# A change to a kernel

A Trainium2 kernel in Tile. Each change is traced through the code before it is run; then its result is given, and at the end why.

## The inputs

From the reference program:

~~~python
D_MODEL = 2048
BATCH = 1
SEQ = 512
DEPTH = 1
HEAD_DIM = 64
MIX_WIDTH = D_MODEL
SWA_WIDTH = 3 * MIX_WIDTH // 8
SWA_HEADS = SWA_WIDTH // HEAD_DIM
SWA_KV_HEADS = SWA_HEADS // 3
SWA_GROUP = SWA_HEADS // SWA_KV_HEADS
WINDOW = 128
SWA_BLOCK = 128
REL_BUCKETS = 32
REL_MAX_DIST = 128
GLA_WIDTH = 3 * MIX_WIDTH // 8
GLA_HEADS = 4
GLA_DV = GLA_WIDTH // GLA_HEADS
GLA_DK = GLA_DV // 2
GLA_LOWRANK = 16
GLA_CHUNK = 64
GATE_NORMALIZER = 16.0
GATE_LOG_MIN = -1.0
SB_WIDTH = MIX_WIDTH - SWA_WIDTH - GLA_WIDTH
SB_HEADS = SB_WIDTH // HEAD_DIM
SB_BLOCK = 128
D_FF = 4 * D_MODEL
RMS_EPS = 1e-6
NEG_INF = -1e30
PROJ_SIZES = (
    SWA_WIDTH, SWA_KV_HEADS * HEAD_DIM, SWA_KV_HEADS * HEAD_DIM,
    GLA_HEADS * GLA_DK, GLA_HEADS * GLA_DK, GLA_WIDTH, GLA_WIDTH, GLA_LOWRANK,
    SB_WIDTH, SB_WIDTH, SB_WIDTH,
)
PROJ_WIDTH = sum(PROJ_SIZES)
kernel_name = 'hybrid_swa_gla_stickbreak_block'
_drawn_inputs = setup_inputs
def setup_inputs(seed: int = 0) -> dict:
    key = jax.random.key(seed)
    ks = jax.random.split(key, 15)
    f32 = jnp.float32
    def nrm(k, shape, scale):
        return jax.random.normal(k, shape, f32) * scale
    def gain(k, shape):
        return 1.0 + 0.05 * jax.random.normal(k, shape, f32)
    return {
        'x': nrm(ks[0], (BATCH, SEQ, D_MODEL), 1.0),
        'norm_mix': gain(ks[1], (DEPTH, D_MODEL)),
        'w_in': nrm(ks[2], (DEPTH, D_MODEL, PROJ_WIDTH), D_MODEL ** -0.5),
        'swa_sinks': nrm(ks[3], (DEPTH, SWA_HEADS), 0.5),
        'rel_bias': nrm(ks[4], (REL_BUCKETS, SWA_HEADS), 0.5),
        'gla_gate_w': nrm(ks[5], (DEPTH, GLA_LOWRANK, GLA_HEADS * GLA_DK), GLA_LOWRANK ** -0.5),
        'gla_gate_b': nrm(ks[6], (DEPTH, GLA_HEADS * GLA_DK), 0.1),
        'gla_norm': gain(ks[7], (DEPTH, GLA_DV)),
        'swa_out_norm': gain(ks[8], (DEPTH, SWA_WIDTH)),
        'sb_out_norm': gain(ks[9], (DEPTH, SB_WIDTH)),
        'w_out': nrm(ks[10], (DEPTH, MIX_WIDTH, D_MODEL), MIX_WIDTH ** -0.5),
        'norm_mlp': gain(ks[11], (DEPTH, D_MODEL)),
        'w_mlp_in': nrm(ks[12], (DEPTH, D_MODEL, D_FF), D_MODEL ** -0.5),
        'w_mlp_out': nrm(ks[13], (DEPTH, D_FF, D_MODEL), D_FF ** -0.5),
        'norm_final': gain(ks[14], (D_MODEL,)),
    }
def setup_inputs(seed=0):
    import zlib
    import numpy as np
    out = dict(_drawn_inputs(seed))
    spreads = {}
    factors = {'swa_sinks': 5.782,
     'gla_gate_b': 4.081,
     'gla_norm': 10.212,
     'sb_out_norm': 7.697,
     'swa_out_norm': 4.263,
     'norm_mlp': 2.99}
    for name, (base, spread) in spreads.items():
        noise = np.random.default_rng([zlib.crc32(name.encode()), seed]).standard_normal(out[name].shape)
        drawn = base * np.exp(spread * noise) if base else spread * noise
        out[name] = __import__('jax').numpy.asarray(drawn.astype(out[name].dtype))
    for name, factor in factors.items():
        out[name] = (out[name] * factor).astype(out[name].dtype)
    return out
~~~

## The kernel

This version passes the check below.

~~~python
import math
from contextlib import ExitStack, nullcontext
import numpy as np
import concourse.bass as bass
import concourse.tile as tile
from concourse import mybir
from concourse._compat import with_exitstack
F32 = mybir.dt.float32
F32R = mybir.dt.float32r
BF16 = mybir.dt.bfloat16
I32 = mybir.dt.int32
AF = mybir.ActivationFunctionType
ALU = mybir.AluOpType
AX = mybir.AxisListType
P = 128
SEQ = 512
NT = SEQ // P
DM = 2048
DFF = 8192
HD = 64
SWA_H = 12
SWA_KV = 4
GLA_H = 4
DK = 96
DV = 192
LR = 16
SB_H = 8
EPS = 1e-6
NEG = -1e30
O_AQ, O_AK, O_AV = 0, 768, 1024
O_BQ, O_BK, O_BV, O_BR, O_LR = 1280, 1664, 2048, 2816, 3584
O_CQ, O_CK, O_CV = 3600, 4112, 4624
def host_constants():
    f = np.float32
    c = np.zeros((P, 4 * P + 2), f)
    i = np.arange(P)
    same = (i[:, None] // 64) == (i[None, :] // 64)
    c[:, 0:P] = np.eye(P, dtype=f)
    c[:, P : 2 * P] = ((i[:, None] <= i[None, :]) & same).astype(f)
    c[:, 2 * P : 3 * P] = ((i[:, None] > i[None, :]) & same).astype(f)
    c[:, 3 * P] = i < 64
    c[:, 3 * P + 1] = i >= 64
    c[:, 3 * P + 2 :] = np.where(i[None, :] >= i[:, None], f(NEG), f(0))
    dist = 255 - np.arange(384)
    inside = (dist >= 0) & (dist < 128)
    d = np.clip(dist, 0, 127)
    ratio = np.log(np.maximum(d, 1).astype(f) / f(16)) / f(math.log(128 / 16))
    large = np.minimum(16 + (ratio * f(16)).astype(np.int32), 31)
    bucket = np.where(d < 16, d, large)
    oh = np.zeros((33, 384), f)
    oh[bucket[inside], np.nonzero(inside)[0]] = 1
    oh[32] = np.where(inside, f(0), f(NEG))
    return c, oh
@with_exitstack
def trunk(ctx, tc, x, norm_mix, w_in, sinks, rel_bias, gate_w, gate_b, gla_norm,
          swa_norm, sb_norm, w_out, norm_mlp, w1, w2, norm_final, hconst, honehot, out):
    nc = tc.nc
    V, S, G, T = nc.vector, nc.scalar, nc.gpsimd, nc.tensor
    S.preload_act_table_set("natural_log_exp_and_others")
    cst = ctx.enter_context(tc.tile_pool(name="cst", bufs=1))
    wp = ctx.enter_context(tc.tile_pool(name="wp", bufs=2))
    tp4 = ctx.enter_context(tc.tile_pool(name="tp4", bufs=4))
    sm = ctx.enter_context(tc.tile_pool(name="sm", bufs=4))
    dp = ctx.enter_context(tc.tile_pool(name="dp", bufs=1, space=bass.MemoryType.DRAM))
    pg = ctx.enter_context(tc.tile_pool(name="pg", bufs=4, space=bass.MemoryType.PSUM))
    pz = ctx.enter_context(tc.tile_pool(name="pz", bufs=4, space=bass.MemoryType.PSUM))
    def bcast(src, n, parts=P):
        return src.rearrange("(o n) -> o n", o=1).broadcast_to([parts, n])
    ident = cst.tile([P, P], F32, name="ident")
    nc.sync.dma_start(ident, hconst[:, 0:P])
    mhalf = cst.tile([P, 4], F32, name="mhalf")
    V.memset(mhalf, -0.5)
    def rsqrt_mean(ss, n, width):
        v = sm.tile([P, n], F32, tag=f"v{n}", name="v")
        V.tensor_scalar(out=v, in0=ss, scalar1=1.0 / width, scalar2=EPS, op0=ALU.mult, op1=ALU.add)
        r = sm.tile([P, n], F32, tag=f"r{n}", name="r")
        G.tensor_tensor(out=r, in0=v, in1=mhalf[:, :n], op=ALU.pow)
        return r
    def split_psum(ps_ap, hi_ap, lo_ap):
        S.activation(hi_ap, ps_ap, AF.Copy)
        V.tensor_tensor(out=lo_ap, in0=ps_ap, in1=hi_ap.bitcast(F32), op=ALU.subtract)
    def weights(segs, first=True):
        parts = []
        with tc.high_priority() if first else nullcontext():
            raw = wp.tile([P, 4, 512], F32, tag="raw", name="raw", bufs=2)
            c = 0
            for ap in segs:
                w = ap.shape[1]
                nc.sync.dma_start(raw[:, :, c : c + w], ap.rearrange("(k p) n -> p k n", p=P))
                c += w
            for half in range(2):
                part = raw[:, 2 * half : 2 * half + 2]
                hi = wp.tile([P, 2, 512], F32R, tag="whi", name="whi", bufs=3)
                lo = wp.tile([P, 2, 512], F32R, tag="wlo", name="wlo", bufs=3)
                S.activation(hi, part, AF.Copy)
                V.tensor_tensor(out=lo, in0=part, in1=hi.bitcast(F32), op=ALU.subtract)
                parts.append((hi, lo))
        return parts
    def products(ps, stat, mov, first, last):
        (sh, sl), (mh, ml) = stat, mov
        T.matmul(ps, lhsT=sh, rhs=mh, start=first, stop=False)
        T.matmul(ps, lhsT=sh, rhs=ml, start=False, stop=False)
        T.matmul(ps, lhsT=sl, rhs=mh, start=False, stop=last)
    def gemm_block(groups, acts, orient, evac, ahead=None):
        banks = []
        ng = len(groups)
        for gi, segs in enumerate(groups):
            wt = ahead(gi) if ahead else weights(segs)
            ah, al = acts[gi]
            for j in range(4):
                if gi == 0:
                    banks.append(pg.tile([P, 512], F32, tag="acc", name="acc"))
                js = slice(j * P, (j + 1) * P)
                for k in range(4):
                    wh, wl = wt[k // 2]
                    kk = k % 2
                    first = gi == 0 and k == 0
                    last = gi == ng - 1 and k == 3
                    if orient == "A":
                        products(banks[j], (ah[:, k, js], al[:, k, js]), (wh[:, kk], wl[:, kk]), first, last)
                    else:
                        products(banks[j], (wh[:, kk, js], wl[:, kk, js]), (ah[:, k], al[:, k]), first, last)
                if gi == ng - 1:
                    evac(j, banks[j])
    ph1 = ExitStack()
    hp = ph1.enter_context(tc.tile_pool(name="hp", bufs=4, side="right"))
    p0 = ph1.enter_context(tc.tile_pool(name="p0", bufs=1))
    ps = ph1.enter_context(tc.tile_pool(name="ps", bufs=1))
    p1 = ph1.enter_context(tc.tile_pool(name="p1", bufs=1))
    def new_h(name):
        return (hp.tile([P, 4, 512], F32R, tag="hh", name=name + "h"),
                hp.tile([P, 4, 512], F32R, tag="hl", name=name + "l"))
    def t4k(name, shape):
        return tp4.tile(list(shape), F32, tag="t", name=name)
    def sa(name, shape=(P, 512), dt=F32):
        return ps.tile(list(shape), dt, tag="sa", name=name, bufs=6)
    def sb(name, shape=(P, 384), dt=F32):
        return p0.tile(list(shape), dt, tag="sb", name=name, bufs=6)
    def own(tag, bufs, name, shape=(P, 512), dt=F32):
        pool = ps if tag in ("raw2", "qkh", "v", "bias") else p0 if tag in ("bqk", "bv", "ob") else p1
        return pool.tile(list(shape), dt, tag=tag, name=name, bufs=bufs)
    def raw2(name):
        return own("raw2", 3, name)
    def qkh(name, shape=(P, 512), dt=F32):
        return own("qkh", 6, name, shape, dt)
    def stage(name):
        return own("stage", 3, name)
    def values(name):
        return own("v", 2, name, (P, NT, HD))
    def junk():
        return tp4.tile([P, 512], BF16, tag="junk", name="junk", bufs=2)
    def kgroups(cols):
        return [[w_in[g * 512 : (g + 1) * 512, a:b] for a, b in cols] for g in range(4)]
    gT = cst.tile([P, 16], F32, name="gT")
    nc.sync.dma_start(gT, norm_mix)
    hT = [new_h(f"hT{q}") for q in range(4)]
    ssq = sm.tile([P, NT, 4], F32, tag="ssq", name="ssq")
    cv_groups = kgroups([(O_CV, O_CV + 512)])
    cv_weights = {}
    for q in range(4):
        xs = []
        for t in range(NT):
            xt = [raw2] * 3 + [qkh] * 6 + [stage] * 3 + [sa] * 4
            xt = xt[4 * q + t]("xt")
            nc.sync.dma_start(xt, x[t * P : (t + 1) * P, q * 512 : (q + 1) * 512])
            xs.append(xt)
        if q < 2:
            cv_weights[q] = weights(cv_groups[q], False)
        for a in range(4):
            tp = pz.tile([P, 512], F32, tag="z", name="tp")
            for t in range(NT):
                T.transpose(out=tp[:, t * P : (t + 1) * P], in_=xs[t][:, a * P : (a + 1) * P], identity=ident)
            g = gT[:, 4 * q + a : 4 * q + a + 1]
            S.activation(hT[q][0][:, a], tp, AF.Copy, scale=g)
            V.scalar_tensor_tensor(out=hT[q][1][:, a], in0=tp, scalar=g, in1=hT[q][0][:, a].bitcast(F32),
                                   op0=ALU.mult, op1=ALU.subtract)
        for t in range(NT):
            S.activation(junk(), xs[t], AF.Square, accum_out=ssq[:, t, q : q + 1])
    ss4 = sm.tile([P, NT], F32, tag="ss4", name="ss4")
    V.reduce_sum(ss4, ssq, axis=AX.X)
    rt = cst.tile([P, NT], F32, name="rt")
    V.tensor_copy(rt, rsqrt_mean(ss4, NT, DM))
    R = p1.tile([P, SEQ], F32, name="R")
    ones = p1.tile([P, P], F32, name="ones")
    V.memset(ones, 1.0)
    def spread_rows():
        rp_ = pz.tile([P, 512], F32, tag="z", name="rps")
        for t in range(NT):
            diag = sb("diag", (P, P))
            V.tensor_scalar_mul(diag, ident, rt[:, t : t + 1])
            T.matmul(rp_[:, t * P : (t + 1) * P], lhsT=ones, rhs=diag, start=True, stop=True)
        V.tensor_copy(R, rp_)
    dmix = {k: dp.tile([SEQ, w], F32, name=f"dmix{k}") for k, w in ((1536, 512), (0, 512), (512, 256), (768, 256), (1024, 512))}
    ev = [0]
    def scale_out(dst, src, scale):
        ev[0] += 1
        if ev[0] % 2:
            S.activation(dst, src, AF.Copy, scale=scale)
        else:
            V.tensor_scalar_mul(dst, src, scale)
    def copy_out(dst, src):
        ev[0] += 1
        if ev[0] % 2:
            S.copy(dst, src)
        else:
            V.tensor_copy(dst, src)
    def ev_rows(dst):
        def f(j, ps):
            tl = stage("rows")
            scale_out(tl, ps, rt[:, j : j + 1])
            nc.sync.dma_start(dst(j), tl)
        return f
    def ev_cols(dst):
        def f(j, ps):
            tl = stage("cols")
            V.tensor_tensor(out=tl, in0=ps, in1=R, op=ALU.mult)
            nc.sync.dma_start(dst[j], tl)
        return f
    def pipeline(items, stages, between=None):
        state = [dict() for _ in items]
        for step in range(len(items) + len(stages) - 1):
            if between and step in between:
                between[step]()
            for si in range(len(stages) - 1, -1, -1):
                k = step - si
                if 0 <= k < len(items):
                    stages[si](state[k], *items[k])
    QS = HD ** -0.5
    dcv = dp.tile([SEQ, 512], F32, name="dcv")
    dcq, dck = ([dp.tile([P, SEQ], F32, name=f"{n}{j}") for j in range(4)] for n in ("dcq", "dck"))
    def cv_ahead(gi):
        return cv_weights[gi] if gi in cv_weights else weights(cv_groups[gi])
    gemm_block(cv_groups, hT, "A", ev_rows(lambda j: dcv[j * P : (j + 1) * P]), cv_ahead)
    spread_rows()
    con = p1.tile([P, 2 * P + 2], F32, name="con")
    nc.sync.dma_start(con, hconst[:, P : 3 * P + 2])
    tri = con[:, 0:P]
    later = con[:, P : 2 * P]
    ind = con[:, 2 * P : 2 * P + 2]
    negf = sb("negf", (P, P))
    nc.sync.dma_start(negf, hconst[:, 3 * P + 2 :])
    identb = p0.tile([P, P], BF16, name="identb")
    negb = p0.tile([P, P], BF16, name="negb")
    V.tensor_copy(identb, ident)
    V.tensor_copy(negb, negf)
    sinkb = ps.tile([P, SWA_H], F32, name="sinkb")
    nc.sync.dma_start(sinkb, bcast(sinks, SWA_H))
    ggla = p1.tile([P, DV], F32, name="ggla")
    nc.sync.dma_start(ggla, bcast(gla_norm, DV))
    gw2 = p1.tile([33, 384], F32, name="gw2")
    nc.sync.dma_start(gw2[0:16], gate_w)
    nc.sync.dma_start(gw2[16:32], gate_w)
    nc.sync.dma_start(gw2[32:33], gate_b.rearrange("(o n) -> o n", o=1))
    rb = p1.tile([33, SWA_H], F32, name="rb")
    nc.sync.dma_start(rb[0:32], rel_bias)
    V.memset(rb[32:33], 1.0)
    oh = sa("oh", (33, 384))
    nc.sync.dma_start(oh, honehot)
    bps = pz.tile([P, 512], F32, tag="z", name="bps")
    T.matmul(bps[:SWA_H, :384], lhsT=rb, rhs=oh, start=True, stop=True)
    bv_sb = sa("bv_sb", (SWA_H, 384))
    V.tensor_copy(bv_sb, bps[:SWA_H, :384])
    bdram = dp.tile([SWA_H, P, 384], F32, name="bdram")
    nc.sync.dma_start(bdram, bv_sb.rearrange("h (o c) -> h o c", o=1).broadcast_to([SWA_H, P, 384]))
    gemm_block(kgroups([(O_CQ, O_CQ + 512)]), hT, "W", ev_cols(dcq))
    gemm_block(kgroups([(O_CK, O_CK + 512)]), hT, "W", ev_cols(dck))
    def twice(src):
        raw = raw2("raw2")
        for u in range(2):
            nc.sync.dma_start(raw[u * HD : (u + 1) * HD], src)
        return raw
    def split_q(raw):
        qh = qkh("qh", dt=F32R)
        S.activation(qh, raw, AF.Copy, scale=QS)
        hi = slice(HD, P)
        V.scalar_tensor_tensor(out=qh[hi], in0=raw[hi], scalar=QS, in1=qh[hi].bitcast(F32),
                               op0=ALU.mult, op1=ALU.subtract)
        return qh
    def split_k(raw):
        kh = qkh("kh", dt=F32R)
        kl = qkh("kl", (HD, 512), F32R)
        S.activation(kh, raw, AF.Copy)
        V.tensor_tensor(out=kl, in0=raw[:HD], in1=kh[:HD].bitcast(F32), op=ALU.subtract)
        return kh, kl
    def qk(z, qh, qs, k, ks, last=True):
        kh, kl = k
        T.matmul(z, lhsT=qh[:, qs], rhs=kh[:, ks], start=True, stop=False, skip_group_check=True)
        T.matmul(z, lhsT=qh[:HD, qs], rhs=kl[:, ks], start=False, stop=last, skip_group_check=True)
    hd, oC = {}, {}
    oc = [t4k("oc", (P, 2, 512)) for _ in range(2)]
    def sb_load(st, h, i):
        if i == 0:
            rows = slice(h % 2 * HD, h % 2 * HD + HD)
            v = values("cv")
            hd[h] = [twice(dcq[h // 2][rows]), twice(dck[h // 2][rows]), v]
            nc.sync.dma_start(v, dcv[:, h * HD : (h + 1) * HD].rearrange("(j p) d -> p j d", p=P))
    def sb_split(st, h, i):
        if i == 0:
            q, k, v = hd[h]
            hd[h] = split_q(q), split_k(k), v
    def sb_logits(st, h, i):
        n = (i + 1) * P
        m = max(n, 256)
        z = st["z"] = pz.tile([P, 512], F32, tag="z", name="z")
        qh, k, _ = hd[h]
        qk(z[:, :m], qh, slice(i * P, n), k, slice(0, m), False)
        T.matmul(z[:, i * P : n], lhsT=identb, rhs=negb, start=False, stop=True, skip_group_check=True)
        e = st["e"] = sa("e")
        S.activation(e[:, :n], z[:, :n], AF.Abs)
        S.activation(e[:, :n], e[:, :n], AF.Exp, scale=-1.0)
        S.activation(e[:, :n], e[:, :n], AF.Ln, bias=1.0)
    def sb_weights(st, h, i):
        n = (i + 1) * P
        z, e = st["z"], st["e"]
        V.scalar_tensor_tensor(out=e[:, :n], in0=z[:, :n], scalar=0.0, in1=e[:, :n], op0=ALU.max, op1=ALU.add)
        c = st["c"] = sa("c")
        rev = slice(n - 1, None, -1)
        V.tensor_tensor_scan(out=c[:, rev], data0=e[:, rev], data1=e[:, rev],
                             initial=0.0, op0=ALU.add, op1=ALU.bypass)
        V.tensor_tensor(out=c[:, :n], in0=z[:, :n], in1=c[:, :n], op=ALU.subtract)
        S.activation(c[:, :n], c[:, :n], AF.Exp)
    def sb_transpose(st, h, i):
        n = (i + 1) * P
        tp = pz.tile([P, 512], F32, tag="z", name="wtp")
        for j in range(i + 1):
            T.transpose(out=tp[:, j * P : (j + 1) * P], in_=st["c"][:, j * P : (j + 1) * P], identity=ident)
        wT = st["wT"] = sa("wT")
        copy_out(wT[:, :n], tp[:, :n])
    def sb_values(st, h, i):
        u = h % 2
        if i == 0 and u == 0:
            oC[h // 2] = pz.tile([P, 512], F32, tag="z", name="oC")
        o = oC[h // 2]
        c = i * P + u * HD
        for j in range(i + 1):
            T.matmul(o[:, c : c + HD], lhsT=st["wT"][:, j * P : (j + 1) * P], rhs=hd[h][2][:, j],
                     start=(i == 0 and u == 0 and j == 0), stop=(i == NT - 1 and u == 1 and j == i),
                     skip_group_check=True)
        if u == 1 and i == NT - 1:
            for a in range(2):
                copy_out(oc[a][:, :, h // 2 * P : (h // 2 + 1) * P],
                         o[:, a * 256 : (a + 1) * 256].rearrange("p (i c) -> p i c", i=2))
    pipeline([(h, i) for h in range(SB_H) for i in range(NT)],
             [sb_load, sb_split, sb_logits, sb_weights, sb_transpose, sb_values])
    gsb = sa("gsb")
    nc.sync.dma_start(gsb, bcast(sb_norm, 512))
    ss = sm.tile([P, NT], F32, tag="ss4", name="ss4")
    for i in range(NT):
        S.activation(junk(), oc[i // 2][:, i % 2], AF.Square, accum_out=ss[:, i : i + 1])
    r = rsqrt_mean(ss, NT, 512)
    for i in range(NT):
        o = oc[i // 2][:, i % 2]
        V.scalar_tensor_tensor(out=o, in0=o, scalar=r[:, i : i + 1], in1=gsb, op0=ALU.mult, op1=ALU.mult)
        nc.sync.dma_start(dmix[1536][i * P : (i + 1) * P], o)
    dsil = [dp.tile([P, 768], F32, name=f"dsil{t}") for t in range(NT)]
    dav = dp.tile([SEQ, 256], F32, name="dav")
    def silu_rows(j, ps, c0):
        n = ps.shape[1]
        b, e = own("bqk", 3, "br", (P, 384))[:, :n], own("bv", 3, "sil", (P, 384))[:, :n]
        V.tensor_scalar_mul(b, ps, rt[:, j : j + 1])
        S.activation(e, b, AF.Abs)
        S.activation(e, e, AF.Exp, scale=-1.0)
        S.activation(e, e, AF.Ln, bias=1.0)
        V.scalar_tensor_tensor(out=e, in0=b, scalar=0.0, in1=e, op0=ALU.min, op1=ALU.subtract)
        S.activation(e, e, AF.Exp)
        V.tensor_tensor(out=e, in0=b, in1=e, op=ALU.mult)
        nc.sync.dma_start(dsil[j][:, c0 : c0 + n], e)
    def ev_avr(j, ps):
        a = own("avst", 1, "av", (P, 256))
        S.activation(a, ps[:, :256], AF.Copy, scale=rt[:, j : j + 1])
        nc.sync.dma_start(dav[j * P : (j + 1) * P], a)
        silu_rows(j, ps[:, 256:], 0)
    gemm_block(kgroups([(O_AV, O_AV + 256), (O_BR, O_BR + 256)]), hT, "A", ev_avr)
    def ev_br(j, ps):
        for u in range(2):
            silu_rows(j, ps[:, u * 256 : (u + 1) * 256], 256 + u * 256)
    gemm_block(kgroups([(O_BR + 256, O_BR + 768)]), hT, "A", ev_br)
    lraw = sa("lraw", (P, 16, LR))
    nc.sync.dma_start(lraw, w_in[:, O_LR : O_LR + LR].rearrange("(k p) n -> p k n", p=P))
    lsp = sa("lsp", (P, 16, 2 * LR), F32R)
    S.activation(lsp[:, :, 0:LR], lraw, AF.Copy)
    V.tensor_tensor(out=lsp[:, :, LR:], in0=lraw, in1=lsp[:, :, 0:LR].bitcast(F32), op=ALU.subtract)
    lps = pz.tile([P, 512], F32, tag="z", name="lps")
    for k in range(16):
        ah, al = hT[k // 4]
        T.matmul(lps[: 2 * LR], lhsT=lsp[:, k], rhs=ah[:, k % 4], start=(k == 0), stop=False)
        T.matmul(lps[: 2 * LR], lhsT=lsp[:, k], rhs=al[:, k % 4], start=False, stop=(k == 15))
    blr = p1.tile([33, 512], F32, tag="blr", name="blr")
    V.memset(blr[32:33], 1.0)
    V.tensor_tensor(out=blr[0:32], in0=lps[0:32], in1=R[0:32], op=ALU.mult)
    dbc = [[dp.tile([P, 512], F32, name=f"dbc{i}{t}") for t in range(NT)] for i in range(3)]
    def b_block(i):
        gemm_block(kgroups([(O_BQ + i * 512, O_BQ + (i + 1) * 512)]), hT, "A", ev_rows(lambda j: dbc[i][j]))
    b_block(0)
    b_block(1)
    def b_rows(tag, name, t, c0):
        tl = own(tag, 3, name, (P, 384))
        a = 0
        while a < 384:
            i, c = divmod(c0 + a, 512)
            n = min(384 - a, 512 - c)
            nc.sync.dma_start(tl[:, a : a + n], dbc[i][t][:, c : c + n])
            a += n
        return tl
    trim = tri.bitcast(I32).rearrange("p (o q) -> p o q", o=1).broadcast_to([P, 4, P])
    gst = [None]
    def gl_load(st, t):
        st["bq"], st["bk"] = b_rows("bqk", "bq", t, 0), b_rows("bqk", "bk", t, 384)
    def gl_gates(st, t):
        ts = slice(t * P, (t + 1) * P)
        zp = pz.tile([P, 512], F32, tag="z", name="gate")
        T.matmul(zp[:, :384], lhsT=blr[:, ts], rhs=gw2, start=True, stop=True)
        g = sb("g")
        S.activation(g, zp[:, :384], AF.Abs)
        S.activation(g, g, AF.Exp, scale=-1.0)
        S.activation(g, g, AF.Ln, bias=1.0)
        V.scalar_tensor_tensor(out=g, in0=zp[:, :384], scalar=0.0, in1=g, op0=ALU.min, op1=ALU.subtract)
        V.tensor_scalar(out=g, in0=g, scalar1=1.0 / 16.0, scalar2=-1.0, op0=ALU.mult, op1=ALU.max)
        bp = pz.tile([P, 512], F32, tag="z", name="bcum")
        T.matmul(bp[:, :384], lhsT=tri, rhs=g, start=True, stop=True)
        qd, ki, ke = st["qd"], st["ki"], st["ke"] = sb("qd"), sb("ki"), sb("ke")
        S.activation(qd, bp[:, :384], AF.Exp)
        S.activation(ki, bp[:, :384], AF.Exp, scale=-1.0)
        V.scalar_tensor_tensor(out=qd, in0=st["bq"], scalar=DK ** -0.5, in1=qd, op0=ALU.mult, op1=ALU.mult)
        G.tensor_tensor(out=ki, in0=st["bk"], in1=ki, op=ALU.mult)
        lp = pz.tile([P, 512], F32, tag="z", name="blater")
        T.matmul(lp[:, :384], lhsT=later, rhs=g, start=True, stop=True)
        for h in range(GLA_H):
            T.matmul(lp[:DK, 384 + 2 * h : 386 + 2 * h], lhsT=g[:, h * DK : (h + 1) * DK], rhs=ind, start=True, stop=True)
        S.activation(ke, lp[:, :384], AF.Exp)
        dec = st["dec"] = sm.tile([P, 8], F32, tag="dec", name="dec")
        S.activation(dec[:DK], lp[:DK, 384:392], AF.Exp)
        G.tensor_tensor(out=ke, in0=st["bk"], in1=ke, op=ALU.mult)
    def gl_scores(st, t):
        if t:
            load_v(st, t)
        for nm in ("qd", "ki"):
            tp = pz.tile([P, 512], F32, tag="z", name="gtp")
            for h in range(GLA_H):
                T.transpose(out=tp[:DK, h * P : (h + 1) * P], in_=st[nm][:, h * DK : (h + 1) * DK], identity=ident)
            dT = st[nm + "T"] = t4k("dT", (P, 512))
            copy_out(dT[:DK], tp[:DK])
        sp = pz.tile([P, 512], F32, tag="z", name="sp")
        for h in range(GLA_H):
            hs = slice(h * P, (h + 1) * P)
            T.matmul(sp[:, hs], lhsT=st["kiT"][:DK, hs], rhs=st["qdT"][:DK, hs], start=True, stop=True)
        sc = st["sc"] = sa("sc")
        G.memset(sc, 0.0)
        V.copy_predicated(sc.rearrange("p (h q) -> p h q", q=P), trim, sp.rearrange("p (h q) -> p h q", q=P))
    def load_v(st, t):
        st["bv"] = b_rows("bv", "bva", t, 768), b_rows("bv", "bvb", t, 1152)
    def gl_values(st, t):
        if t == 0:
            load_v(st, t)
        prev = []
        ke, dec, qdT, sc = (st[n] for n in ("ke", "dec", "qdT", "sc"))
        for c in range(2):
            state = gst[0]
            prev.append(state)
            if t == NT - 1 and c == 1:
                break
            cs = slice(c * 64, c * 64 + 64)
            new = tp4.tile([DK, 768], F32, tag="t1", name="st", bufs=2)
            for pr, vt in enumerate(st["bv"]):
                dsp = pz.tile([P, 512], F32, tag="z", name="dsp")
                for u in range(2):
                    h = 2 * pr + u
                    us = slice(u * DV, (u + 1) * DV)
                    T.matmul(dsp[:DK, us], lhsT=ke[cs, h * DK : (h + 1) * DK], rhs=vt[cs, us], start=True, stop=True)
                for u in range(2):
                    h = 2 * pr + u
                    hv = slice(h * DV, (h + 1) * DV)
                    us = slice(u * DV, (u + 1) * DV)
                    if state is None:
                        V.tensor_copy(new[:, hv], dsp[:DK, us])
                    else:
                        V.scalar_tensor_tensor(out=new[:, hv], in0=state[:, hv], scalar=dec[:DK, 2 * h + c : 2 * h + c + 1],
                                               in1=dsp[:DK, us], op0=ALU.mult, op1=ALU.add)
            gst[0] = new
        ssb = sm.tile([P, GLA_H], F32, tag="ssb", name="ssb")
        ob = []
        for pr, vt in enumerate(st["bv"]):
            o = pz.tile([P, 512], F32, tag="z", name="oB")
            for u in range(2):
                h = 2 * pr + u
                us = slice(u * DV, (u + 1) * DV)
                hv = slice(h * DV, (h + 1) * DV)
                T.matmul(o[:, us], lhsT=sc[:, h * P : (h + 1) * P], rhs=vt[:, us], start=(u == 0), stop=False,
                         skip_group_check=True)
                for c in range(2):
                    if prev[c] is not None:
                        cs = slice(c * 64, c * 64 + 64)
                        T.matmul(o[cs, us], lhsT=qdT[:DK, h * P + c * 64 : h * P + c * 64 + 64], rhs=prev[c][:, hv],
                                 start=False, stop=(u == 1 and c == 1), skip_group_check=True)
            for u in range(2):
                h = 2 * pr + u
                S.activation(junk()[:, :DV], o[:, u * DV : (u + 1) * DV], AF.Square, accum_out=ssb[:, h : h + 1])
            obp = own("ob", 3, "ob", (P, 384))
            V.tensor_copy(obp, o[:, :384])
            ob.append(obp)
        st["ob"], st["r"] = ob, rsqrt_mean(ssb, GLA_H, DV)
        st["sil"] = own("gsil", 1, "sil", (P, 768))
        nc.sync.dma_start(st["sil"], dsil[t])
    def gl_out(st, t):
        ts = slice(t * P, (t + 1) * P)
        for h in range(GLA_H):
            a = st["ob"][h // 2][:, h % 2 * DV : h % 2 * DV + DV]
            V.scalar_tensor_tensor(out=a, in0=a, scalar=st["r"][:, h : h + 1], in1=ggla, op0=ALU.mult, op1=ALU.mult)
        for pr in range(2):
            a = st["ob"][pr]
            G.tensor_tensor(out=a, in0=a, in1=st["sil"][:, pr * 384 : (pr + 1) * 384], op=ALU.mult)
        nc.sync.dma_start(dmix[768][ts], st["ob"][0][:, :256])
        nc.sync.dma_start(dmix[1024][ts, :128], st["ob"][0][:, 256:])
        nc.sync.dma_start(dmix[1024][ts, 128:], st["ob"][1])
    pipeline([(t,) for t in range(NT)], [gl_load, gl_gates, gl_scores, gl_values, gl_out],
             {3: lambda: b_block(2)})
    daqk = [[dp.tile([P, SEQ], F32, name=f"daqk{half}{j}") for j in range(4)] for half in range(2)]
    def aqk_block(half):
        gemm_block(kgroups([(O_AQ + 384 * half, O_AQ + 384 * half + 384), (O_AK + 128 * half, O_AK + 128 * half + 128)]),
                   hT, "W", ev_cols(daqk[half]))
    aqk_block(0)
    oa = [t4k("oa", (P, 768)) for _ in range(NT)]
    kv, qb, sw, oA = {}, {}, {}, {}
    def sw_load(st, h, ip):
        if ip:
            return
        g = h // 3
        blk = daqk[h // 6]
        if h % 3 == 0:
            v = values("av")
            kv[g] = [twice(blk[3][g % 2 * HD : (g % 2 + 1) * HD]), v]
            nc.sync.dma_start(v, dav[:, g * HD : (g + 1) * HD].rearrange("(j p) d -> p j d", p=P))
        bias = own("bias", 2, "bias", (P, 256))
        bsrc = bdram[h]
        nc.sync.dma_start(bias, bass.AP(bsrc.tensor, bsrc.offset + P - 1, [[383, P], [1, 256]]))
        qb[h] = [twice(blk[h % 6 // 2][h % 2 * HD : (h % 2 + 1) * HD]), bias]
    def sw_split(st, h, ip):
        if ip:
            return
        g = h // 3
        if h % 3 == 0:
            kv[g][0] = split_k(kv[g][0])
        qb[h][0] = split_q(qb[h][0])
    def sw_logits(st, h, ip):
        if h % 2 == 0 and ip == 0:
            sw[h // 2] = [sm.tile([P, NT, 2], F32, tag=n, name=n, bufs=3) for n in ("mx", "nm", "den")]
        mx, nm, den = sw[h // 2]
        qh, bias = qb[h]
        z = pz.tile([P, 512], F32, tag="z", name="z")
        L = st["L"] = sa("L")
        for u in range(2):
            i = 2 * ip + u
            k0 = max(i - 1, 0) * P
            qk(z[:, u * 256 : (u + 1) * 256], qh, slice(i * P, (i + 1) * P), kv[h // 3][0], slice(k0, k0 + 256))
        for u in range(2):
            i = 2 * ip + u
            n = 256 if i else P
            us = slice(u * 256, u * 256 + n)
            V.tensor_tensor_reduce(out=L[:, us], in0=z[:, us], in1=bias[:, 256 - n :], scale=1.0,
                                   scalar=sinkb[:, h : h + 1], op0=ALU.add, op1=ALU.max,
                                   accum_out=mx[:, i, h % 2 : h % 2 + 1])
        ii = slice(2 * ip, 2 * ip + 2)
        V.tensor_scalar_mul(nm[:, ii, h % 2], mx[:, ii, h % 2], -1.0)
    def sw_probs(st, h, ip):
        mx, nm, den = sw[h // 2]
        hu = slice(h % 2, h % 2 + 1)
        for u in range(2):
            i = 2 * ip + u
            us = slice(u * 256, u * 256 + (256 if i else P))
            S.activation(st["L"][:, us], st["L"][:, us], AF.Exp, bias=nm[:, i, hu], accum_out=den[:, i, hu])
    def sw_transpose(st, h, ip):
        pool, tag = (pz, "z") if h < 7 else (pg, "acc")
        tp = pool.tile([P, 512], F32, tag=tag, name="ptp")
        pT = st["pT"] = sa("pT")
        for u in range(2):
            for j in range(2 if ip + u else 1):
                s = u * 256 + j * P
                T.transpose(out=tp[:, s : s + P], in_=st["L"][:, s : s + P], identity=ident)
        if ip:
            copy_out(pT, tp)
        else:
            copy_out(pT[:, :P], tp[:, :P])
            copy_out(pT[:, 256:], tp[:, 256:])
    def sw_values(st, h, ip):
        hu, hq = h % 2, h // 2
        if hu == 0 and ip == 0:
            oA[hq] = pz.tile([P, 512], F32, tag="z", name="oA")
        o = oA[hq]
        v = kv[h // 3][1]
        for u in range(2):
            i = 2 * ip + u
            c = i * P + hu * HD
            for j in range(2 if i else 1):
                s = u * 256 + j * P
                T.matmul(o[:, c : c + HD], lhsT=st["pT"][:, s : s + P], rhs=v[:, max(i - 1, 0) + j],
                         start=(hu == 0 and i == 0 and j == 0), stop=(hu == 1 and i == NT - 1 and j == 1),
                         skip_group_check=True)
        if hu == 0 or ip == 0:
            return
        mx, nm, den = sw[hq]
        es = sm.tile([P, NT, 2], F32, tag="es", name="es")
        pair = sinkb[:, h - 1 : h + 1].rearrange("p (o a) -> p o a", o=1).broadcast_to([P, NT, 2])
        V.tensor_tensor(out=es, in0=pair, in1=mx, op=ALU.subtract)
        S.activation(es, es, AF.Exp)
        V.tensor_tensor(out=es, in0=es, in1=den, op=ALU.add)
        V.reciprocal(es, es)
        for i in range(NT):
            V.tensor_tensor(out=oa[i][:, hq * P : (hq + 1) * P].rearrange("p (a d) -> p a d", a=2),
                            in0=o[:, i * P : (i + 1) * P].rearrange("p (a d) -> p a d", a=2),
                            in1=es[:, i].rearrange("p (a o) -> p a o", o=1).broadcast_to([P, 2, HD]), op=ALU.mult)
    pipeline([(h, ip) for h in range(SWA_H) for ip in range(2)],
             [sw_load, sw_split, sw_logits, sw_probs, sw_transpose, sw_values],
             {12: lambda: aqk_block(1)})
    gswa = [sa("gswa", (P, 384)) for _ in range(2)]
    for c in range(2):
        nc.sync.dma_start(gswa[c], bcast(swa_norm[c * 384 : (c + 1) * 384], 384))
    ss = sm.tile([P, NT, 2], F32, tag="ss8", name="ss8")
    for i in range(NT):
        for c in range(2):
            S.activation(junk()[:, :384], oa[i][:, c * 384 : (c + 1) * 384], AF.Square, accum_out=ss[:, i, c : c + 1])
    ssr = sm.tile([P, NT], F32, tag="ss4", name="ss4")
    V.reduce_sum(ssr, ss, axis=AX.X)
    r = rsqrt_mean(ssr, NT, 768)
    for i in range(NT):
        for c in range(2):
            o = oa[i][:, c * 384 : (c + 1) * 384]
            V.scalar_tensor_tensor(out=o, in0=o, scalar=r[:, i : i + 1], in1=gswa[c], op0=ALU.mult, op1=ALU.mult)
        nc.sync.dma_start(dmix[0][i * P : (i + 1) * P], oa[i][:, :512])
        nc.sync.dma_start(dmix[512][i * P : (i + 1) * P], oa[i][:, 512:])
    ph1.close()
    s1 = ctx.enter_context(tc.tile_pool(name="s1", bufs=16, side="right", reuse_waits="tile"))
    s2 = ctx.enter_context(tc.tile_pool(name="s2", bufs=14, side="right", reuse_waits="tile"))
    rp = ctx.enter_context(tc.tile_pool(name="rp", bufs=2, reuse_waits="tile"))
    def slot(pool, name, shape, dt=F32):
        return pool.tile(list(shape), dt, tag="s", name=name)
    nbank = [0]
    def bank(name):
        ring = [(pg, "acc")] * 4 + [(pz, "z")] * 4
        pool, tag = ring[nbank[0] % 8]
        nbank[0] += 1
        return pool.tile([P, 512], F32, tag=tag, name=name)
    def add(out_, a, b, eng=G):
        eng.tensor_tensor(out=out_, in0=a, in1=b, op=ALU.add)
    def sub(out_, a, b, eng=G):
        eng.tensor_tensor(out=out_, in0=a, in1=b, op=ALU.subtract)
    ORDER = ("A11", "S1", "S2", "A12", "S3", "S4", "A22")
    ORDER0 = ("A11", "A12", "S1", "S2", "S4", "S3", "A22")
    def t_operands(quad, order):
        b11, b12, b21, b22 = ([quad(i, j, h) for h in range(2)] for i in (1, 2) for j in (1, 2))
        shape = [P, b11[0].shape[1], b11[0].shape[2]]
        def diff(o, a, b):
            for h in range(2):
                sub(o[h], a[h], b[h])
        t1 = []
        src = {"A11": b11, "S1": t1, "S2": b11, "A12": b21, "S3": b12, "S4": b22, "A22": b21}
        for p in order:
            with tc.high_priority():
                if p == "A11":
                    t1.extend(tp4.tile(shape, F32, tag="t1", name="t1", bufs=2) for _ in range(2))
                    diff(t1, b12, b11)
                    diff(b12, b22, b12)
                elif p == "S1":
                    diff(b11, b22, t1)
                elif p == "A22":
                    diff(b21, b21, b11)
                res = []
                for half in src[p]:
                    hi = wp.tile(shape, F32R, tag="whi", name="whi", bufs=3)
                    lo = wp.tile(shape, F32R, tag="wlo", name="wlo", bufs=3)
                    S.activation(hi, half, AF.Copy)
                    V.tensor_tensor(out=lo, in0=half, in1=hi.bitcast(F32), op=ALU.subtract)
                    res.append((hi, lo))
            yield p, res
    def raw_tiles(srcs):
        res = []
        with tc.high_priority():
            for i, ap in enumerate(srcs):
                raw = (wp, rp)[i // 2].tile([P, 4, 512], F32, tag="raw", name="raw", bufs=2)
                nc.sync.dma_start(raw, ap.rearrange("(k p) n -> p k n", p=P))
                res.append(raw)
        return res
    def strassen(quad, sops, mm, nb, after, order=ORDER, before=None):
        X = Y = Z = None
        for p, wt in t_operands(quad, order):
            if before:
                before(p)
            if p == "A11":
                X = dst = [bank("X") for _ in range(nb)]
            elif p == "S1":
                Z = dst = [bank("Z") for _ in range(nb)]
            elif p == "A12":
                Y = dst = [bank("Y") for _ in range(nb)]
            else:
                dst = Z if p == "S4" else X
            for h in range(2):
                mm(dst, sops[p], wt[h], h, h == 0 and p in ("A11", "S1", "A12"))
            after(p, X, Y, Z)
    def row_group(acc, sops, wsrc, k1, k2, done=None):
        for np_ in range(2):
            raws = raw_tiles([wsrc[k : k + 512, n * 1024 + np_ * 512 : n * 1024 + np_ * 512 + 512]
                              for k in (k1, k2) for n in range(2)])
            def quad(i, j, h):
                return raws[2 * (i - 1) + j - 1][:, 2 * h : 2 * h + 2]
            def mm(dst, s, wt, h, start):
                (sh, sl, _), (wh, wl) = s, wt
                for u in range(2):
                    us = slice(u * P, (u + 1) * P)
                    for k in range(2):
                        kc = 2 * h + k
                        T.matmul(dst[u], lhsT=sh[:, kc, us], rhs=wh[:, k], start=start and k == 0, stop=False, skip_group_check=True)
                        T.matmul(dst[u], lhsT=sh[:, kc, us], rhs=wl[:, k], start=False, stop=False, skip_group_check=True)
                        T.matmul(dst[u], lhsT=sl[:, kc, us], rhs=wh[:, k], start=False, stop=h == 1 and k == 1, skip_group_check=True)
            def after(p, X, Y, Z):
                todo = {"A11": (X, 0, 0), "S1": (Z, 1, 1), "S2": (X, 0, 1), "A12": (Y, 0, 0),
                        "S3": (X, 1, 1), "S4": (Z, 0, 1), "A22": (X, 1, 0)}[p]
                bk, th, nh = todo
                for u in range(2):
                    a = acc[2 * th + u][nh][:, np_ * 512 : np_ * 512 + 512]
                    V.tensor_tensor(out=a, in0=bk[u], in1=a, op=ALU.add)
                if done:
                    done(p, np_)
            strassen(quad, sops, mm, 2, after)
    places = [s1] * 8 + [s2] * 3
    def new_op():
        pool = places.pop(0)
        return slot(pool, "sh", (P, 4, 256), F32R), slot(pool, "sl", (P, 4, 256), F32R), pool
    def will_free(*names_ops):
        places.extend(op[2] for op in names_ops)
    def split_bank(ps, hi, lo):
        S.activation(hi, ps, AF.Copy)
        V.tensor_tensor(out=lo, in0=ps, in1=hi.bitcast(F32), op=ALU.subtract)
    def nat_transpose(nat, op, u):
        ps = bank("tp")
        for k in range(4):
            T.transpose(out=ps[:, k * P : (k + 1) * P], in_=nat[:, k * P : (k + 1) * P], identity=ident)
        us = slice(u * P, (u + 1) * P)
        split_bank(ps.rearrange("p (k q) -> p k q", q=P), op[0][:, :, us], op[1][:, :, us])
    def load_acc(src):
        rows = []
        for t in range(NT):
            rows.append([slot(s2, "acc", (P, 1024)) for _ in range(2)])
            for nh in range(2):
                nc.sync.dma_start(rows[t][nh], src(t, nh))
        return rows
    def s_operands(a, put, spare, eng, order=ORDER):
        def each(f, o, x, y):
            for u, tiles in enumerate(zip(o, x, y)):
                f(*tiles, eng[u % len(eng)])
        t = []
        for p in order:
            if p == "S1":
                each(sub, a[1, 1], a[1, 1], a[2, 1])
                each(add, a[2, 1], a[2, 1], a[2, 2])
            elif p == "S2":
                t.extend(spare())
                each(sub, t, a[2, 2], a[1, 1])
            elif p == "S4":
                each(sub, a[1, 2], a[1, 2], t)
            put(p, {"A11": a[1, 1], "S1": a[2, 1], "S2": t, "A12": a[1, 2], "S3": a[1, 1],
                    "S4": a[1, 2], "A22": a[2, 2]}[p])
            yield p
    QUADS = ((1, 1), (2, 1), (2, 2), (1, 2))
    def mixed_operands(k1, k2, tile_=lambda n: tp4.tile([P, 2, 512], F32, tag="t", name=n)):
        a, sops = {}, {}
        for i, j in QUADS:
            n = tile_("nat")
            k0, c0 = (k1, k2)[j - 1], 0
            while c0 < 512:
                src = dmix[k0 + c0]
                w = src.shape[1]
                nc.sync.dma_start(n[:, :, c0 : c0 + w], src[(i - 1) * 256 : i * 256].rearrange("(u p) c -> p u c", p=P))
                c0 += w
            a[i, j] = [n]
        def put(name, tiles):
            op = sops[name] = new_op()
            for u in range(2):
                nat_transpose(tiles[0][:, u], op, u)
        list(s_operands(a, put, lambda: [tile_("nat")], (V,)))
        will_free(*(sops[p] for p in ORDER))
        return sops
    sops = mixed_operands(1536, 1024, lambda n: slot(s2, n, (P, 2, 512)))
    acc = load_acc(lambda t, nh: x[t * P : (t + 1) * P, nh * 1024 : (nh + 1) * 1024])
    row_group(acc, sops, w_out, 1536, 1024)
    sops = mixed_operands(0, 512)
    dx2 = [[dp.tile([P, 1024], F32, name=f"dx2{t}{nh}") for nh in range(2)] for t in range(NT)]
    gml = []
    for nh in range(2):
        g = tp4.tile([P, 1024], F32, tag="t", name="gml")
        nc.sync.dma_start(g, bcast(norm_mlp[nh * 1024 : (nh + 1) * 1024], 1024))
        gml.append(g)
    up_ops = {}
    xsq = [sm.tile([P, 4], F32, tag="ssq4", name="xsq") for _ in range(NT)]
    quad = {(th + 1, nh + 1): [acc[2 * th + u][nh] for u in range(2)] for th in range(2) for nh in range(2)}
    places.extend([s2] * 3)
    def put2(name, tiles):
        ops = up_ops[name] = [new_op(), new_op()]
        for u in range(2):
            for h in range(2):
                nat_transpose(tiles[u][:, h * 512 : (h + 1) * 512], ops[h], u)
    def norm_rows(th):
        for u in range(2):
            t = 2 * th + u
            ss = sm.tile([P, 1], F32, tag="ss", name="ss")
            V.reduce_sum(ss, xsq[t], axis=AX.X)
            r = rsqrt_mean(ss, 1, DM)
            for nh in range(2):
                q = quad[th + 1, nh + 1]
                dst = q[u]
                if (th, nh) == (1, 0):
                    dst = tp4.tile([P, 1024], F32, tag="t", name="hn")
                V.scalar_tensor_tensor(out=dst, in0=q[u], scalar=r, in1=gml[nh], op0=ALU.mult, op1=ALU.mult)
                q[u] = dst
    FINAL = {"A12": (0, 0), "S3": (1, 1), "S4": (0, 1), "A22": (1, 0)}
    def squares(sq, p, np_):
        if p in FINAL:
            th, nh = FINAL[p]
            for u in range(2):
                t = 2 * th + u
                junk = tp4.tile([P, 512], BF16, tag="junk", name="junk", bufs=2)
                S.activation(junk, acc[t][nh][:, np_ * 512 : np_ * 512 + 512], AF.Square,
                             accum_out=sq[t][:, 2 * np_ + nh : 2 * np_ + nh + 1])
    def x2_done(p, np_):
        squares(xsq, p, np_)
        if p in FINAL:
            th, nh = FINAL[p]
            for u in range(2):
                t = 2 * th + u
                cs = slice(np_ * 512, np_ * 512 + 512)
                nc.sync.dma_start(dx2[t][nh][:, cs], acc[t][nh][:, cs])
        if np_ == 1 and p == "S4":
            norm_rows(0)
    row_group(acc, sops, w_out, 0, 512, x2_done)
    up_gen = s_operands(quad, put2, lambda: [acc[2 + u][0] for u in range(2)], (V, G), ORDER0)
    def up_operand(p):
        assert next(up_gen) == p
        if p == "A12":
            norm_rows(1)
    NG = DFF // 1024
    da = [dp.tile([1024, SEQ], F32, name=f"da{g}") for g in range(NG)]
    for b in range(DFF // 512):
        raws = raw_tiles([w1[k * 512 : (k + 1) * 512, b * 512 : (b + 1) * 512] for k in range(4)])
        def wquad(i, j, h):
            return raws[2 * (i - 1) + h][:, :, (j - 1) * 256 : j * 256]
        def mm(dst, s, wt, h, start):
            (sh, sl, _), (wh, wl) = s[h], wt
            for j in range(2):
                js = slice(j * P, (j + 1) * P)
                o = dst[0][:, j * 256 : (j + 1) * 256]
                for k in range(4):
                    T.matmul(o, lhsT=wh[:, k, js], rhs=sh[:, k], start=start and j == 0 and k == 0, stop=False, skip_group_check=True)
                    T.matmul(o, lhsT=wh[:, k, js], rhs=sl[:, k], start=False, stop=False, skip_group_check=True)
                    T.matmul(o, lhsT=wl[:, k, js], rhs=sh[:, k], start=False, stop=h == 1 and k == 3, skip_group_check=True)
        ot = [tp4.tile([P, 2, 512], F32, tag="t", name="ot") for _ in range(2)]
        def view(th, nh):
            return ot[nh][:, :, th * 256 : (th + 1) * 256]
        def finish(th, nh):
            v = view(th, nh)
            G.tensor_tensor(out=v, in0=v, in1=v, op=ALU.mult)
        def after(p, X, Y, Z):
            bk = {"S1": Z, "S4": Z, "A12": Y}.get(p, X)[0].rearrange("p (j q) -> p j q", j=2)
            th, nh, first = {"A11": (0, 0, 1), "S1": (1, 1, 1), "S2": (0, 1, 1), "A12": (0, 0, 0),
                             "S3": (1, 1, 0), "S4": (0, 1, 0), "A22": (1, 0, 1)}[p]
            v = view(th, nh)
            if p == "A22":
                S.activation(v, bk, AF.Relu)
            elif first:
                S.copy(v, bk)
            else:
                V.tensor_tensor(out=v, in0=bk, in1=v, op=ALU.add)
                S.activation(v, v, AF.Relu)
            if not first or p == "A22":
                finish(th, nh)
        strassen(wquad, up_ops, mm, 1, after, *((ORDER0, up_operand) if b == 0 else ()))
        for nh in range(2):
            r0 = b % 2 * 512 + nh * 256
            nc.sync.dma_start(da[b // 2][r0 : r0 + 256].rearrange("(j p) q -> p j q", p=P), ot[nh])
    fsq = [sm.tile([P, 4], F32, tag="ssq4", name="fsq") for _ in range(NT)]
    gfin = []
    def finish_rows(t):
        ss = sm.tile([P, 1], F32, tag="ss", name="ss")
        V.reduce_sum(ss, fsq[t], axis=AX.X)
        r = rsqrt_mean(ss, 1, DM)
        for nh in range(2):
            V.scalar_tensor_tensor(out=acc[t][nh], in0=acc[t][nh], scalar=r, in1=gfin[nh], op0=ALU.mult, op1=ALU.mult)
            nc.sync.dma_start(out[t * P : (t + 1) * P, nh * 1024 : (nh + 1) * 1024], acc[t][nh])
    def y_done(p, np_):
        squares(fsq, p, np_)
        if np_ == 1 and p in ("S4", "A22"):
            th = 0 if p == "S4" else 1
            for u in range(2):
                finish_rows(2 * th + u)
    will_free(*(op for p in ORDER for op in up_ops[p]))
    del places[11:]
    def down_operands(g):
        a, sops = {}, {}
        for i, j in QUADS:
            if g == 0 and j == 2:
                v = slot(s2, "av", (P, 4, 256))
            else:
                v = tp4.tile([P, 4, 256], F32, tag="t", name="av")
            k0 = (j - 1) * 512
            nc.sync.dma_start(v, da[g][k0 : k0 + 512, (i - 1) * 256 : i * 256].rearrange("(k p) q -> p k q", p=P))
            a[i, j] = [v]
        def put(name, tiles):
            op = sops[name] = new_op()
            S.activation(op[0], tiles[0], AF.Copy)
            V.tensor_tensor(out=op[1], in0=tiles[0], in1=op[0].bitcast(F32), op=ALU.subtract)
        list(s_operands(a, put, lambda: [tp4.tile([P, 4, 256], F32, tag="t", name="av")], (G,)))
        will_free(*(sops[p] for p in ORDER))
        return sops
    for g in range(NG):
        sops = down_operands(g)
        if g == 0:
            acc = load_acc(lambda t, nh: dx2[t][nh])
        if g == NG - 1:
            for nh in range(2):
                gt = slot(s2, "gfin", (P, 1024))
                nc.sync.dma_start(gt, bcast(norm_final[nh * 1024 : (nh + 1) * 1024], 1024))
                gfin.append(gt)
        row_group(acc, sops, w2, g * 1024, g * 1024 + 512, y_done if g == NG - 1 else None)
_INS = ['x', 'norm_mix', 'w_in', 'swa_sinks', 'rel_bias', 'gla_gate_w', 'gla_gate_b', 'gla_norm',
        'swa_out_norm', 'sb_out_norm', 'w_out', 'norm_mlp', 'w_mlp_in', 'w_mlp_out', 'norm_final']
def kernel(**inputs):
    import concourse.bacc as _bacc
    from concourse.bass_utils import run_bass_kernel_spmd as _run
    nc = _bacc.Bacc("TRN2", target_bir_lowering=False, num_devices=1)
    arrays, args = {}, []
    def add(name, a):
        arrays[name] = a
        args.append(nc.dram_tensor(name, a.shape, mybir.dt.from_np(a.dtype), kind="ExternalInput").ap())
    for name in _INS:
        a = np.ascontiguousarray(inputs[name])
        if name not in ("rel_bias", "norm_final"):
            a = a[0]
        if name == "norm_mix":
            a = a.reshape(16, P).T
        add(f"in_{name}", np.ascontiguousarray(a))
    c, oh = host_constants()
    add("const_masks", c)
    add("const_buckets", oh)
    args.append(nc.dram_tensor("out", (SEQ, DM), F32, kind="ExternalOutput").ap())
    with tile.TileContext(nc, schedule_with_timeline_sim=True) as tc:
        trunk(tc, *args)
    r = _run(nc, [arrays], core_ids=[0])
    return np.asarray(r.results[0]["out"]).reshape(1, SEQ, DM)
~~~

## The check

Each version is built for the chip and then run in the instruction-level simulator with its race detector on. The run must end, and the outputs must be finite and agree with the reference within bounds. A version can fail by a data race, a semaphore race, a deadlock, NaN or inf, wrong values, a read of memory that it has not written, or a refusal by the build. The simulator fills memory that was never written with NaN and refuses most reads of bytes that still belong to an earlier tile. Tile gives a tile its slot at its first write; tiles of one tag take their slots in the order in which the code first writes them, while other ready work may be reordered; a deadlock over slots is found when the kernel is built. The race detector takes semaphore waits and drains, with what follows from them, as order. Queue order serves between TensorE's matmuls and transposes, except in the row-tile case below; on another engine it does not order a compute instruction's write after an earlier compute instruction's read, whatever the distance. It also counts as data races, when nothing orders them, two engines on one PSUM bank and 32-partition quadrant, reads included; two matmuls from different row tiles of one tiling mode into one bank and quadrant; and two Pool instructions in which different Q7 cores both read or both write the same 16 partitions, the cores being counted from each operand's start partition. A wait on an engine's compute instruction covers its earlier compute instructions. Most reads of SBUF or PSUM bytes last written under another tensor's name are refused, padding included.

## Change 1, to the kernel above

~~~diff
--- before.py
+++ after.py
@@ -629,7 +629,8 @@
         nc.sync.dma_start(dmix[512][i * P : (i + 1) * P], oa[i][:, 512:])
     ph1.close()
     s1 = ctx.enter_context(tc.tile_pool(name="s1", bufs=16, side="right", reuse_waits="tile"))
-    s2 = ctx.enter_context(tc.tile_pool(name="s2", bufs=14, side="right", reuse_waits="tile"))
+    s3 = ctx.enter_context(tc.tile_pool(name="s3", bufs=6, side="right", reuse_waits="tile"))
+    s2 = ctx.enter_context(tc.tile_pool(name="s2", bufs=8, side="right", reuse_waits="tile"))
     rp = ctx.enter_context(tc.tile_pool(name="rp", bufs=2, reuse_waits="tile"))
     def slot(pool, name, shape, dt=F32):
         return pool.tile(list(shape), dt, tag="s", name=name)
@@ -720,7 +721,7 @@
                 if done:
                     done(p, np_)
             strassen(quad, sops, mm, 2, after)
-    places = [s1] * 8 + [s2] * 3
+    places = [s1] * 8 + [s3] * 3
     def new_op():
         pool = places.pop(0)
         return slot(pool, "sh", (P, 4, 256), F32R), slot(pool, "sl", (P, 4, 256), F32R), pool
@@ -778,7 +779,7 @@
         list(s_operands(a, put, lambda: [tile_("nat")], (V,)))
         will_free(*(sops[p] for p in ORDER))
         return sops
-    sops = mixed_operands(1536, 1024, lambda n: slot(s2, n, (P, 2, 512)))
+    sops = mixed_operands(1536, 1024, lambda n: slot(s3, n, (P, 2, 512)))
     acc = load_acc(lambda t, nh: x[t * P : (t + 1) * P, nh * 1024 : (nh + 1) * 1024])
     row_group(acc, sops, w_out, 1536, 1024)
     sops = mixed_operands(0, 512)
@@ -913,8 +914,9 @@
         if g == 0:
             acc = load_acc(lambda t, nh: dx2[t][nh])
         if g == NG - 1:
+            pool = places.pop(0)
             for nh in range(2):
-                gt = slot(s2, "gfin", (P, 1024))
+                gt = slot(pool, "gfin", (P, 1024))
                 nc.sync.dma_start(gt, bcast(norm_final[nh * 1024 : (nh + 1) * 1024], 1024))
                 gfin.append(gt)
         row_group(acc, sops, w2, g * 1024, g * 1024 + 512, y_done if g == NG - 1 else None)
~~~

### Trace

1. The hunks, in order.
   - Pools: `s2` with 14 slots becomes `s3` with 6 and `s2` with 8, both side "right", tag "s".
   - `places = [s1] * 8 + [s3] * 3`: the three extra operand places move from `s2` to `s3`.
   - The first `mixed_operands` takes its "nat" tiles from `s3`.
   - The last `g`: `pool = places.pop(0)`, and the two `gfin` tiles come from that pool.

2. Space. Every tile of these pools is 4 KiB per partition: (4, 256), (1024) or (2, 512) in fp32. 14 slots become 6 + 8, so there is no growth.

3. Does the first `mixed_operands` fit `s3`? It makes four "nat" tiles and one spare, so 5 of 6 slots. Its seven operands pop seven `s1`, 14 of 16 slots. `load_acc` then writes 8 tiles "acc" into `s2`, which fills all 8 slots. This fits.

4. The list by hand. After seven pops `places` is s1, s3, s3, s3; `will_free` appends seven s1. The second `mixed_operands` pops s1, s3, s3, s3, s1, s1, s1. Its six `s3` slots come from the free slot and the five "nat" tiles, whose last readers are transposes of the first set. Left are s1 ×4, then the appended s1, s3, s3, s3, s1, s1, s1. That is 11 entries, and `places.extend([s2] * 3)` makes 14.

5. Do the up operands fit while `acc` holds `s2`? `put2` pops two places per name in the order ORDER0: A11 (s1, s1), A12 (s1, s1), S1 (s1, s3), S2 (s3, s3), S4 (s1, s1), S3 (s1, s2), A22 (s2, s2). S3's second operand needs 2 `s2` slots and A22 needs 4.
   After S4, the spare `t` in `acc[2][0]`, `acc[3][0]` and a[1,2] in `acc[0][1]`, `acc[1][1]` have had their last readers, so four slots come free. S3 takes two. After S3's transposes a[1,1] gives two more, so A22 finds four. It reads `acc[2][1]`, `acc[3][1]`, which stay held meanwhile. The fit is exact and closes.

6. The list after the up product. All 14 entries were popped. `will_free(*(op for p in ORDER for op in up_ops[p]))` appends in ORDER, not ORDER0: A11 s1, s1; S1 s1, s3; S2 s3, s3; A12 s1, s1; S3 s1, s2; S4 s1, s1; A22 s2, s2. `del places[11:]` keeps the first eleven: s1, s1, s1, s3, s3, s3, s1, s1, s1, s2, s1. One `s2` remains, at index 9.

7. Trip g = 0. Two "av" tiles of `s2` take the slots that `acc[2][1]` and `acc[3][1]` leave; the other six go from up operands. Seven pops give s1, s1, s1, s3, s3, s3, s1. Then `acc = load_acc(...)` writes 8 new tiles into `s2`; the "av" tiles and up operands are finished by then, so all 8 slots go to `acc`. `places` is s1, s1, s2, s1, then s1, s1, s1, s3, s3, s3, s1.

8. Trip g = 1. `new_op` pops s1, s1, s2 for A11, S1, S2. S2 therefore needs two `s2` slots, written first by `S.activation(op[0], tiles[0], AF.Copy)` and the subtract after it. Can any `acc` tile leave before that? `row_group` adds into `acc` in every `g`, and `finish_rows` reads and stores each `acc` tile only at `g == NG - 1`. So all 8 slots stay held until g = 7, whose products on those tiles follow the g = 1 products that need this S2 operand.

9. Was that entry harmless with 14 slots? There `acc` held 8 and six remained; g = 0 put three operands in them, and the `s2` operand of g = 1 could wait for one of these, released by the products of g = 0. With 8 slots no such slot exists.

10. The remaining place, `gfin`: its pool is popped at g = 7, after the block of step 8, and cannot alter it.

11. Weighing: steps 2, 3 and 5 close. Step 8 is a cycle over slots on every schedule: the S2 operand waits for `acc`, and the release of `acc` waits for products that include that operand. A deadlock over slots found at the build is forecast.

Verdict before the run: it deadlocks (chance of passing: 4 in 100).

### Result

The version deadlocked.

~~~text
DeadlockException: Deadlock detected!
Tile sh_14261 (needed by I-14263, InstActivation from kernel.py::907) is waiting for a slot of tag 's' of pool 's2' (bufs=8); all of that tag's slots are held by acc_13701, acc_13702, acc_13705, acc_13706, acc_13709, acc_13710, acc_13713, acc_13714.
Tile raw_14548 (needed by I-14549, InstDMACopy from kernel.py::680) is waiting for a slot of tag 'raw' (without tag= or offset=, a tile's tag is its name) of pool 'rp' (bufs=2); all of that tag's slots are held by raw_14286, raw_14288.
Tile av_14824 (needed by I-14825, InstTensorTensor from kernel.py::646) is waiting for a slot of tag 't' of pool 'tp4' (bufs=4); all of that tag's slots are held by av_14259, av_14806, av_14810, av_14812.
Tile raw_14546 (needed by I-14547, InstDMACopy from kernel.py::680) is waiting for a slot of tag 'raw' (without tag= or offset=, a tile's tag is its name) of pool 'wp' (bufs=2); all of that tag's slots are held by raw_14284, raw_14544.
Tile whi_14444 (needed by I-14446, InstActivation from kernel.py::671) is waiting for a slot of tag 'whi' (without tag= or offset=, a tile's tag is its name) of pool 'wp' (bufs=3); all of that tag's slots are held by whi_14370, whi_14374, whi_14440.
If the tiles on a line above must be live at the same time, raise bufs= for their tag or give some of them another tag.
  line 944, in kernel: with tile.TileContext(nc, schedule_with_timeline_sim=True) as tc:
~~~

## Trying a fix

Step 8 found it: `sh_14261` at line 907 is the g = 1 S2 operand, and the eight `acc` tiles hold all 8 slots of `s2`. `del places[11:]` keeps that `s2` place. A repair can keep the eight `s1` and three `s3` places instead.

~~~diff
--- before.py
+++ after.py
@@ -892,5 +892,5 @@
                 finish_rows(2 * th + u)
     will_free(*(op for p in ORDER for op in up_ops[p]))
-    del places[11:]
+    places[:] = [pool for pool in places if pool is not s2]
     def down_operands(g):
         a, sops = {}, {}
~~~

The 14 entries are eight s1, three s3 and three s2, so 11 remain and match 16 + 6 slots. From g = 1 on, a place waits only for an operand used in an earlier product. After 56 pops the head is again an s1 place, last used by A12 of g = 6, so gfin can wait for it. Space is unchanged. The remaining risk is a later slot order or a race that the deadlock hid; it looks small. Chance of passing: 90 in 100.

The patched version passed the check.

The run confirms that the build now orders every trip and that the outputs pass; the patched version was not run on a chip. The patch cures the fault and adds no order: the split into `s3` and `s2` and the pool chosen for `gfin` both stay. It gives up only the one `s2` place that the truncation kept. No run tested the hunks singly.

## Why change 1 failed

The rule that decides the case is that a tile takes a slot of its tag at its first write and waits while all of them are held; it comes from the check's text and the message. A free list must therefore not lend, for an earlier trip, a pool whose slots are all taken until the last trip. Before the change, the pool's 14 slots left six beside `acc`, and operands could reuse those in turn.

On a chip. The build stops while the instructions are being ordered, so no program exists and nothing reaches a chip.

The trace in hindsight. Step 8 decided it, on the list of steps 6 and 7. One side detail is false. Step 4 says of the five "nat" tiles "whose last readers are transposes of the first set": this holds for four. The spare of "S2" is last read by the subtract of "S4", `each(sub, a[1, 2], a[1, 2], t)`. The slots still come free, so nothing else changes. The pass of the patched version settles that the exact fit of step 5 and the `gfin` pop of step 10 build.

To carry over. When a pool is split and a shared free list hands out its parts, replay the list through every pop, return and truncation. Check that no entry that is popped names a pool whose slots are all held, at that point, by tiles whose release waits for work that needs the popped slot.
